# A change to a kernel

A Trainium2 kernel in raw Bass. Each change is traced through the code before it is run; then its result is given, and at the end why.

## The inputs

From the reference program:

~~~python
D_MODEL = 1024
BATCH = 1
SEQ = 256
DEPTH = 2
HEAD_DIM = 64
RMS_EPS = 1e-6
Q_BLOCK = 128
SPARSE_Q_BLOCK = 64
MLA_HEADS = 8
MLA_NOPE = 64
MLA_ROPE = 32
MLA_QK = MLA_NOPE + MLA_ROPE
MLA_V = 64
MLA_Q_RANK = 768
MLA_KV_RANK = 256
ROPE_THETA = 10000.0
MOBA_HEADS = 4
MOBA_BLOCK = 256
MOBA_TOPK = 3
DSA_HEADS = 4
IDX_HEADS = 16
IDX_DIM = 32
DSA_TOPK = 256
D_FF = -(-8 * D_MODEL // (3 * 256)) * 256
IN_WIDTHS = (MLA_Q_RANK, MLA_KV_RANK, MLA_ROPE,
             3 * MOBA_HEADS * HEAD_DIM, 3 * DSA_HEADS * HEAD_DIM,
             IDX_HEADS * IDX_DIM, IDX_DIM, IDX_HEADS, 3 * D_MODEL)
N_IN = sum(IN_WIDTHS)
kernel_name = "hybrid_mla_moba_dsa_gated_block"
_drawn_inputs = setup_inputs
def setup_inputs(seed: int = 0) -> dict:
    key = jax.random.key(seed)
    ks = iter(jax.random.split(key, 32))
    L, D = DEPTH, D_MODEL
    def w(shape, fan_in):
        return jax.random.normal(next(ks), shape, jnp.float32) * fan_in ** -0.5
    def gain(n):
        return 1.0 + 0.02 * jax.random.normal(next(ks), (L, n), jnp.float32)
    return {
        "x": jax.random.normal(next(ks), (BATCH, SEQ, D), jnp.float32),
        "c": jax.random.normal(next(ks), (BATCH, D), jnp.float32),
        "w_ada": w((L, D, 6 * D), D),
        "b_ada": 0.02 * jax.random.normal(next(ks), (L, 6 * D), jnp.float32),
        "norm1": gain(D),
        "w_in": w((L, D, N_IN), D),
        "g_cq": gain(MLA_Q_RANK),
        "w_uq": w((L, MLA_Q_RANK, MLA_HEADS * MLA_QK), MLA_Q_RANK),
        "g_ckv": gain(MLA_KV_RANK),
        "w_ukv": w((L, MLA_KV_RANK, MLA_HEADS * (MLA_NOPE + MLA_V)), MLA_KV_RANK),
        "qn_mla": gain(MLA_QK),
        "kn_mla": gain(MLA_QK),
        "qn_moba": gain(HEAD_DIM),
        "kn_moba": gain(HEAD_DIM),
        "qn_dsa": gain(HEAD_DIM),
        "kn_dsa": gain(HEAD_DIM),
        "w_br_a": w((L, MLA_HEADS * MLA_V, D), MLA_HEADS * MLA_V),
        "w_br_b": w((L, MOBA_HEADS * HEAD_DIM, D), MOBA_HEADS * HEAD_DIM),
        "w_br_c": w((L, DSA_HEADS * HEAD_DIM, D), DSA_HEADS * HEAD_DIM),
        "w_out": w((L, D, D), D),
        "norm2": gain(D),
        "w_gu": w((L, D, 2 * D_FF), D),
        "w_down": w((L, D_FF, D), D_FF),
    }
def setup_inputs(seed=0):
    import zlib
    import numpy as np
    out = dict(_drawn_inputs(seed))
    spreads = {}
    factors = {'g_cq': 8.0,
     'g_ckv': 7.176,
     'qn_mla': 8.0,
     'kn_mla': 8.0,
     'qn_moba': 8.0,
     'kn_moba': 7.447,
     'qn_dsa': 8.0,
     'kn_dsa': 8.0}
    for name, (base, spread) in spreads.items():
        noise = np.random.default_rng([zlib.crc32(name.encode()), seed]).standard_normal(out[name].shape)
        drawn = base * np.exp(spread * noise) if base else spread * noise
        out[name] = __import__('jax').numpy.asarray(drawn.astype(out[name].dtype))
    for name, factor in factors.items():
        out[name] = (out[name] * factor).astype(out[name].dtype)
    return out
~~~

## The kernel

This version passes the check below. Parts that the changes do not touch are left out, as marked.

~~~python
from contextlib import ExitStack
import numpy as np
import concourse.bass as bass
from concourse import mybir
from concourse.bass import ds
F32 = mybir.dt.float32
F32R = mybir.dt.float32r
ALU = mybir.AluOpType
ACT = mybir.ActivationFunctionType
AX_X = mybir.AxisListType.X
P = 128
D = 1024
T = 256
DEPTH = 2
KT = D // P
TT = T // P
# ... lines 17 to 19 left out
A_HEADS, A_NOPE, A_ROPE, A_QK, A_V = 8, 64, 32, 96, 64
Q_RANK, KV_RANK = 768, 256
B_HEADS = C_HEADS = 4
# ... lines 23 to 32 left out
C_G = C_IW + IDX_HEADS
C_BV = C_B + 2 * B_HEADS * HD
C_CV = C_C + 2 * C_HEADS * HD
RING = 3
SLAB = 2048
CHUNKS = 8
# ... lines 39 to 42 left out
S_UKV = S_UQ + 3
S_GATE1 = S_UKV + 1
S_BR = S_GATE1 + 10
S_OUT = S_BR + 4
S_FF = S_OUT + 4
FG = D_FF // 256
NS = S_FF + 3 * FG
# ... lines 50 to 57 left out
ROWS = 48 + 8 + 8 + 6 + 2 + 8
R_N1, R_N2, R_GQ, R_GKV, R_C = 48, 56, 64, 70, 72
K_ID = 0
# ... lines 61 to 66 left out
def constants():
    t = np.zeros((P, K_ALL), np.float32)
    t[:, K_ID:K_ID + P] = np.eye(P)
    for tok in range(TT):
        q = tok * P + np.arange(P)[:, None]
        k = np.arange(P * (tok + 1))[None, :]
        at = tok * P
        t[:, K_CM + at:K_CM + at + k.size] = np.where(k <= q, 0.0, NEG)
        t[:, K_ND + at:K_ND + at + k.size] = np.where(k <= q, -(q - k), NEG)
        half = A_ROPE // 2
# ... lines 77 to 87 left out
    def __init__(self, sem, per_layer, start=0):
        self.sem, self.per_layer, self.start = sem, per_layer, start
    def at(self, l, n):
        return l * self.per_layer + (n + self.start)
class Chain:
    def __init__(self, eng, event, l):
        self.eng, self.event, self.l, self.n = eng, event, l, 0
    def __call__(self, ins):
        ins.then_inc(self.event.sem, 1)
# ... lines 97 to 102 left out
def gate_slab_no(g):
    return S_GATE0 + g if g < 2 else S_GATE1 + g - 2
def gate_bank(g):
    return 4 + g if g < 2 else g % 3 if g < 6 else g % 2
def raw_level(s):
    two = [S_BR + 1, S_BR + 3] + [S_FF + k for k in range(NS - S_FF) if k < 4 or (k < 31 and k % 3 != 1)]
    return 16 * sum(2 if n in two else 1 for n in range(s % RING, s + 1, RING))
HEADS = [("b", h) for h in range(B_HEADS)] + [("a", h) for h in range(A_HEADS)] + [("c", h) for h in range(C_HEADS)]
# ... lines 111 to 118 stand in the diff
          qn_dsa, kn_dsa, w_br_a, w_br_b, w_br_c, w_out, norm2, w_gu, w_down, const, out):
    with ExitStack() as ctx:
        def sb(name, shape, dt=F32):
            return ctx.enter_context(nc.sbuf_tensor(name, shape, dt))
        def event(name, per_layer, start=0):
# ... lines 124 to 127 left out
        x_t = sb("x_t", [P, KT, T])
        h_hi = sb("h_hi", [P, KT, T], F32R)
        h_lo = sb("h_lo", [P, KT, T], F32R)
        proj = sb("proj", [P, TT, C_G])
# ... lines 132 to 135 left out
        acc = sb("acc", [P, 3072])
# ... lines 137 to 143 left out
        rstd = sb("rstd", [P, T])
# ... lines 145 to 152 left out
        eps = small[:, 0:1]
# ... lines 154 to 162 left out
        ss16b = small[:, 64:80]
        qk_t = front[:, 0:16, :]
        pq_t = front[:, 16:20, :]
        own = front[:, 20:32, :].rearrange("p a b -> p (a b)")
# ... lines 167 to 173 stand in the diff
        iq_t = own[:, 2048:3072].rearrange("p (j t) -> p j t", j=4)
        ik_rep = rstd[:, :].rearrange("p (t m) -> p t m", t=TT)
        ada_raw = [front[:, 12 * i:12 * (i + 1), :].rearrange("p a b -> p (a b)") for i in range(2)]
        ada_pro = [qk_t[:, 0:8, :].rearrange("p a b -> p (a b)"), qk_t[:, 8:16, :].rearrange("p a b -> p (a b)"),
                   own[:, 0:2048]]
        vrows = proj[0:ROWS, 0, 2048:2048 + DEPTH * P].rearrange("r (l m) -> r l m", l=DEPTH)
        ident = konst[:, K_ID:K_ID + P]
        causal = konst[:, K_CM:K_CM + P + T]
        neg_dist = konst[:, K_ND:K_ND + P + T]
        k_nope = proj[:, :, 0:1024].rearrange("p t (h e) -> p t h e", h=A_HEADS)[:, :, :, 0:A_NOPE]
        silu_g = [proj[:, 0, 512 * i:512 * (i + 1)] for i in range(2)]
        glu = [proj[:, 1, 512 * i:512 * (i + 1)] for i in range(2)]
        yh, yl = y_hi[:, :, :].rearrange("p a b -> p (a b)"), y_lo[:, :, :].rearrange("p a b -> p (a b)")
        glu_hi = [yh[:, 512 * i:512 * (i + 1)] for i in range(2)]
# ... lines 188 to 193 stand in the diff
        def gate(g):
            if g < 6:
                at = [C_IQ, 1024, C_C][g // 2]
                return proj[:, g % 2, at:at + 512]
            return own[:, (g - 6) * 512:(g - 5) * 512]
        bank = [ctx.enter_context(nc.psum_tensor(f"bank{i}", [P, 512], F32)) for i in range(8)]
# ... lines 200 to 213 left out
        slab_used = event("slab_used", NS, RING)
# ... lines 215 to 222 left out
        hn_done = event("hn_done", 8)
        hhi_done = event("hhi_done", 16)
        hlo_done = event("hlo_done", 8)
# ... lines 226 to 252 left out
        gate_out = event("gate_out", 12)
# ... lines 254 to 267 left out
        p_tp = event("p_tp", NH)
        pt_out = event("pt_out", NH)
        pv_done = event("pv_done", NH)
        y_hi_done = event("y_hi_done", NH // 2)
        y_lo_done = event("y_lo_done", NH // 2)
# ... lines 273 to 281 left out
        dve_chain = event("dve_chain", DVE_LINKS)
# ... lines 283 to 396 left out
        def _(pe):
            pe.wait_ge(konst_in.sem, 16)
            pe.wait_ge(vrows_in.sem, 16 * 6 * DEPTH)
            for l in range(DEPTH):
                last = nc.tensor.transpose(bank[4][:, l * ROWS:(l + 1) * ROWS], vrows[:, l, :], ident[0:ROWS, 0:ROWS])
            last.then_inc(cols_tp.sem, 1)
            pe.wait_ge(x_in.sem, 16)
            for k in range(KT):
                for t in range(TT):
                    at = (k % 2) * T + t * P
                    last = nc.tensor.transpose(bank[k // 2][:, at:at + P], proj[:, t, k * P:(k + 1) * P], ident)
                if k % 2:
                    last.then_inc(x_tp.sem, 1)
            pe.wait_ge(ones_ok.sem, 1)
            pe.sem_inc(slab_used.sem, RING)
            def mod_columns(l, n, mods, used, between=None):
                pe.wait_ge(ada_used.sem, used)
                for j in range(6):
                    b, q = 6 + j // 4, 32 * (j % 4)
                    last = nc.tensor.matmul(bank[b][q:q + 32, :], ones[:, 0:32], acc[:, 512 * j:512 * (j + 1)],
                                            start=True, stop=True)
                last.then_inc(mod_rows.sem, 1)
# ... lines 419 to 423 left out
                for b in range(4):
                    last = nc.tensor.transpose(bank[7][:, 64 * b:64 * (b + 1)],
                                               mod_rows_sb[0:64, 512 + P * b:512 + P * (b + 1)], ident[0:64, 0:64])
                last.then_inc(mod_tp.sem, 1)
            mod_columns(0, 0, 2, KT)
            def slab(l, s0, step=0):
                pe.wait_ge(lo_ready.sem, lo_ready.at(l, step + (s0 + 1)))
# ... lines 431 to 434 left out
            def channel_slab(s0, tiles, first, final):
                slot = s0 % RING
                for o, col, offs, act_hi, act_lo, opens in tiles:
                    for n, off in enumerate(offs):
                        last = passes(o, None, None, w_hi[:, slot, off + col:off + col + P],
                                      w_lo[:, slot, off + col:off + col + P], act_hi[n], act_lo[n],
                                      first and opens and n == 0, final and n == len(offs) - 1)
                return last
            def norm_sums(l, which, b):
                for p in range(4):
                    pe.wait_ge(sq_done.sem, sq_done.at(l, 4 * which + p + 1))
                    for e in range(2):
                        last = nc.tensor.matmul(bank[b][:, 0:T], ones[:, :], norm_pair(p)[:, e * T:(e + 1) * T],
                                                start=(p == 0 and e == 0), stop=(p == 3 and e == 1))
                last.then_inc(ss_done.sem, 1)
            def chunks(l, i, which):
                for cc in which:
                    pe.wait_ge(chunk_out.sem, chunk_out.at(l, 4 * i + (2 * cc + 2 - 4)))
                    for j, (k0, n) in enumerate(KGRP):
                        pe.wait_ge(hlo_done.sem, hlo_done.at(l, (k0 + n + 1) // 2))
                        slab(l, 3 * cc + j, 6 * i)
                        for t in range(TT):
                            for kk in range(n):
                                k = k0 + kk
                                hh, hl = h_hi[:, k, t * P:(t + 1) * P], h_lo[:, k, t * P:(t + 1) * P]
                                wh = w_hi[:, j, kk * CW:(kk + 1) * CW]
                                wl = w_lo[:, j, kk * CW:(kk + 1) * CW]
                                o = bank[2 * cc + t][:, 0:CW]
                                nc.tensor.matmul(o, hh, wh, start=(k == 0), stop=False)
                                nc.tensor.matmul(o, hl, wh, start=False, stop=False)
                                last = nc.tensor.matmul(o, hh, wl, start=False, stop=(k == KT - 1))
                        last.then_inc(slab_used.sem, 1)
            def gate_slab(l, g, tiles=(0, 1)):
                s = gate_slab_no(g)
                slab(l, s)
                if g >= 5:
                    pe.wait_ge(gate_out.sem, gate_out.at(l, g - 2 if g < 8 else g - 1))
                hi, lo = [h_hi[:, k, :] for k in range(KT)], [h_lo[:, k, :] for k in range(KT)]
                last = channel_slab(s, [(bank[gate_bank(g)][:, m * T:(m + 1) * T], m * P, [256 * k for k in range(KT)],
                                         hi, lo, m == 0) for m in tiles], True, True)
                if 1 in tiles:
                    last.then_inc(slab_used.sem, 1)
            def token_slab(l, s, n_k, k0, width, n_chunk, cw, b0, first, final):
                slot = s % RING
                for t in range(TT):
                    for ch in range(n_chunk):
                        for kk in range(n_k):
# ... lines 482 to 487 left out
                            last = nc.tensor.matmul(o, a_hi, w_lo[:, slot, at:at + cw], start=False,
                                                    stop=(final and kk == n_k - 1))
                last.then_inc(slab_used.sem, 1)
            with pe.Fori(0, DEPTH) as l:
# ... lines 492 to 502 left out
                for t in range(TT):
                    last = nc.tensor.transpose(bank[6][:, t * P:(t + 1) * P], ik_rep[:, t, :], ident)
                last.then_inc(idx_tp.sem, 1)
                chunks(l, CHUNKS // 2 - 1, (1,))
                pe.wait_ge(chunk_out.sem, chunk_out.at(l, 2 * CHUNKS))
                for k in range(KT):
                    for t in range(TT):
                        at = (k % 2) * T + t * P
                        last = nc.tensor.transpose(bank[k // 2][:, at:at + P], proj[:, t, k * P:(k + 1) * P], ident)
# ... lines 512 to 534 left out
                for kind, base in ((0, C_C), (1, C_B)):
                    pe.wait_ge(pn_done.sem, pn_done.at(l, kind + 1))
                    for j in range(4):
                        for t in range(TT):
                            at = (j % 2) * T + t * P
                            last = nc.tensor.transpose(bank[4 + 2 * kind + j // 2][:, at:at + P],
                                                       proj[:, t, base + j * P:base + (j + 1) * P], ident)
                    last.then_inc(pair_tp.sem, 1)
# ... lines 543 to 547 left out
                for kind, src in ((0, q_a), (1, k_a)):
# ... lines 549 to 552 left out
                    for h in range(A_HEADS):
                        for t in range(TT):
                            at = (h % 2) * T + t * P
                            m = (t * A_HEADS + h) * A_QK
                            last = nc.tensor.transpose(bank[4 + h // 2][0:A_QK, at:at + P], src[:, m:m + A_QK], ident)
                    last.then_inc(mla_tp.sem, 1)
# ... lines 559 to 571 left out
                    nc.tensor.matmul(b[:, 0:P], q[:, 0:P], k[:, 0:P], start=True, stop=True)
                    nc.tensor.matmul(b[:, P:P + T], q[:, P:T], k[:, :], start=True, stop=True).then_inc(scored.sem, 1)
                def turn_p(n):
                    pe.wait_ge(p_ready.sem, p_ready.at(l, n + 1))
                    if n >= 2:
# ... lines 577 to 583 stand in the diff
                    at = {"a": P * h + A_NOPE, "b": C_BV + HD * h, "c": C_CV + HD * h}[kind]
                    pair = n // 2
                    if n % 2 == 0 and pair >= 2:
                        pe.wait_ge(y_lo_done.sem, y_lo_done.at(l, pair - 1))
                    pe.wait_ge(pt_out.sem, pt_out.at(l, n + 1))
                    r, y = HD * (n % 2), bank[2 + pair % 2]
                    nc.tensor.matmul(y[r:r + HD, 0:T], proj[:, 0, at:at + HD], pt_sb[n % 2][:, 0:T],
                                     start=True, stop=False, skip_group_check=True)
                    nc.tensor.matmul(y[r:r + HD, P:T], proj[:, 1, at:at + HD],
# ... lines 593 to 623 stand in the diff
                    pe.wait_ge(m_lo.sem, m_lo.at(l, 2 * kh + 2))
                    if o == 1:
# ... lines 626 to 635 stand in the diff
                        pe.wait_ge(hlo_done.sem, hlo_done.at(l, 6 + 2 * kg))
                        slab(l, s0 + kg, step)
                        hi, lo = [h_hi[:, 4 * kg + k, :] for k in range(4)], [h_lo[:, 4 * kg + k, :] for k in range(4)]
                        channel_slab(s0 + kg, [(bank[4 + 2 * par + e][:, m * T:(m + 1) * T], 256 * e + m * P,
                                                [512 * k for k in range(4)], hi, lo, m == 0)
                                               for e in range(2) for m in range(2)],
                                     kg == 0, kg == 1).then_inc(slab_used.sem, 1)
                def down(s0, step, par, i, first=False, final=False):
                    pe.wait_ge(glu_lo_done.sem, glu_lo_done.at(l, i + 1))
                    slab(l, s0, step)
                    hi = [glu_hi[par][:, k * T:(k + 1) * T] for k in range(2)]
                    lo = [glu_lo[par][:, k * T:(k + 1) * T] for k in range(2)]
                    channel_slab(s0, [(bank[m // 2][:, (m % 2) * T:(m % 2 + 1) * T], m * P, [0, D], hi, lo, m % 2 == 0)
                                      for m in range(KT)], first, final).then_inc(slab_used.sem, 1)
                gate_up(S_FF, 0, 0, 1)
                gate_up(S_FF + 2, 0, 1, 1)
                down(S_FF + 4, 0, 0, 0, first=True)
                with pe.Fori(0, FF_PAIRS) as b:
                    for e in range(2):
                        gate_up(S_FFL + 3 * e, 6 * b, e, 2 * b + (e + 2))
                        down(S_FFL + 3 * e + 2, 6 * b, (e + 1) % 2, 2 * b + (e + 1))
                gate_up(S_FFE, 0, 0, FG - 1)
# ... lines 658 to 662 left out
            for t in range(TT):
                for k in range(KT):
                    last = nc.tensor.transpose(bank[2 * t + k // 4][:, (k % 4) * P:(k % 4 + 1) * P],
                                               x_t[:, k, t * P:(t + 1) * P], ident)
                    if k % 4 == 3:
                        last.then_inc(out_tp.sem, 1)
        @block.scalar
        def _(act):
            act.sem_inc(chunk_out.sem, 4)
            act.wait_ge(cols_tp.sem, 1)
            nc.scalar.activation(cols[:, :, :].rearrange("p l r -> p (l r)"), bank[4][:, 0:DEPTH * ROWS],
                                 ACT.Copy).then_inc(cols_ok.sem, 1)
            act.wait_ge(cols_ok.sem, 1)
            nc.scalar.activation(cond[:], cols[:, 0, R_C:R_C + KT], ACT.Silu).then_inc(cond_done.sem, 1)
            for b in range(4):
                act.wait_ge(x_tp.sem, b + 1)
                nc.scalar.activation(x_t[:, 2 * b:2 * b + 2, :].rearrange("p a t -> p (a t)"), bank[b][:, :],
                                     ACT.Copy).then_inc(x_done.sem, 2)
            def mod_rows_copy(l, n):
                act.wait_ge(mod_rows.sem, mod_rows.at(l, n))
                nc.scalar.activation(mod_rows_sb[:, 0:512], bank[6][:, :], ACT.Copy).then_inc(mod_rows_out.sem, 1)
# ... lines 684 to 686 left out
            def hi(l, s0):
                hi_loop(l, s0, 0)
            def hi_loop(l, s0, i):
                slot, n = s0 % RING, slab_words(s0)
                act.wait_ge(raw_in[slot].sem, raw_in[slot].at(l, i * (raw_level(s0 + 6) - raw_level(s0)) + raw_level(s0)))
                act.wait_ge(slab_used.sem, slab_used.at(l, 6 * i + (s0 + 1 - RING)))
                nc.scalar.activation(w_hi[:, slot, 0:n], raw[:, slot, 0:n], ACT.Copy).then_inc(hi_ready.sem, 1)
            def norm(l, which):
                for p in range(4):
                    act.wait_ge(x_done.sem, x_done.at(l, 2 * p + 2 + (8 if which else 0) - 8))
# ... lines 697 to 703 stand in the diff
                for p in range(4):
                    act.wait_ge(hn_done.sem, hn_done.at(l, 4 * which + p + 1))
                    for e in range(2):
                        k = 2 * p + e
                        nc.scalar.activation(h_hi[:, k, :], norm_pair(p)[:, e * T:(e + 1) * T], ACT.Identity,
                                             bias=shift[:, k:k + 1], scale=scale[:, k:k + 1]).then_inc(hhi_done.sem, 1)
            def chunks(l, i, which, loop):
                for cc in which:
                    for j in range(3):
                        s = 3 * cc + j + 2
                        hi_loop(l, s, i) if loop else hi(l, 6 * i + s)
                    act.wait_ge(slab_used.sem, slab_used.at(l, 6 * i + 3 * (cc + 1)))
                    for t in range(TT):
                        nc.scalar.activation(proj[:, t, ds((CHUNKS - 1 - cc) * CW - 2 * CW * i, CW)],
                                             bank[2 * cc + t][:, 0:CW], ACT.Copy).then_inc(chunk_out.sem, 1)
            def gate_act(l, g):
                s = gate_slab_no(g)
                act.wait_ge(slab_used.sem, slab_used.at(l, s + 1))
                nc.scalar.activation(gate(g), bank[gate_bank(g)][:, :], ACT.Tanh, scale=0.5).then_inc(gate_out.sem, 1)
            act.wait_ge(zeros_ok.sem, 3)
            with act.Fori(0, DEPTH) as l:
                link = Chain(act, act_chain, l)
# ... lines 726 to 732 left out
                for j in range(2):
                    nc.scalar.activation(iq_t[:, 2 * j:2 * j + 2, :].rearrange("p a t -> p (a t)"), bank[4 + j][:, :],
                                         ACT.Copy).then_inc(iqt_done.sem, 1)
                chunks(l, CHUNKS // 2 - 1, (1,), False)
                act.wait_ge(cq_tp.sem, cq_tp.at(l, 1))
                for k in range(KT):
                    nc.scalar.activation(y_hi[:, k, :], bank[k // 2][:, (k % 2) * T:(k % 2 + 1) * T], ACT.Copy,
                                         scale=pcol[:, R_GQ + k:R_GQ + k + 1]).then_inc(cq_hi.sem, 1)
# ... lines 741 to 758 left out
                for m, n in ((0, Q_RANK), (1, KV_RANK)):
                    nc.scalar.activation(ssc[:, 2 * m:2 * m + 2], ssc[:, 2 * m:2 * m + 2], ACT.Sqrt, bias=eps,
                                         scale=1.0 / n).then_inc(cq_std.sem, 1)
# ... lines 762 to 772 left out
                for t in range(TT):
                    for ch in range(2):
                        at = t * Q_RANK + 384 * ch
                        nc.scalar.activation(q_a[:, at:at + 384], bank[2 * t + ch][:, 0:384], ACT.Copy,
                                             scale=ssc[:, t:t + 1]).then_inc(uq_out.sem, 1)
                act.wait_ge(uq_out.sem, uq_out.at(l, 4))
                for h in range(IDX_HEADS):
# ... lines 780 to 782 left out
                    if h == IDX_HEADS // 2:
                        act.wait_ge(slab_used.sem, slab_used.at(l, S_UKV + 1))
                        for t in range(TT):
                            for ch in range(2):
                                nc.scalar.activation(proj[:, t, 512 * ch:512 * (ch + 1)], bank[2 * t + ch][:, :],
                                                     ACT.Copy, scale=ssc[:, 2 + t:3 + t]).then_inc(ukv_out.sem, 1)
# ... lines 789 to 793 left out
                for kind in range(2):
                    act.wait_ge(pair_tp.sem, pair_tp.at(l, kind + 1))
                    nc.scalar.activation(pq_t[:, 2 * kind:2 * kind + 2, :].rearrange("p a t -> p (a t)"),
                                         bank[4 + 2 * kind][:, :], ACT.Copy).then_inc(pq_out.sem, 1)
# ... lines 798 to 801 left out
                nc.scalar.activation(ss16, ss16, ACT.Sqrt, bias=eps, scale=1.0 / A_QK).then_inc(mstd_done.sem, 1)
# ... lines 803 to 806 left out
                nc.scalar.activation(ss16b, ss16b, ACT.Sqrt, bias=eps, scale=1.0 / A_QK).then_inc(mstd_done.sem, 1)
# ... lines 808 to 810 left out
                for kind in range(2):
                    act.wait_ge(mla_tp.sem, mla_tp.at(l, kind + 1))
                    for b in range(2):
                        m = A_HEADS * kind + 2 * b
                        nc.scalar.activation(qk_t[0:A_QK, m:m + 2, :].rearrange("p a t -> p (a t)"),
                                             bank[4 + b][0:A_QK, :], ACT.Copy).then_inc(mla_out_a.sem, 1)
                    if kind == 0:
                        gate_act(l, 6)
                        hi(l, S_GATE1 + 7)
                gate_act(l, 7)
                def expo(n):
                    kind, h = HEADS[n]
# ... lines 823 to 848 stand in the diff
                    for q in range(2):
                        act.wait_ge(m_done.sem, m_done.at(l, 2 * hf + q + 1))
                        k = 4 * hf + 2 * q
                        nc.scalar.activation(h_hi[:, k:k + 2, :].rearrange("p a t -> p (a t)"),
                                             merged(hf)[:, 512 * q:512 * (q + 1)], ACT.Copy, scale=0.5)\
                            .then_inc(m_hi.sem, 1)
                for s in range(S_OUT + 2, S_FF + 2):
                    hi(l, s)
                norm(l, 1)
                def silu_glu(s_last, step, par, i):
                    act.wait_ge(slab_used.sem, slab_used.at(l, step + (s_last + 1)))
                    nc.scalar.activation(silu_g[par], bank[4 + 2 * par][:, :], ACT.Silu).then_inc(silu_done.sem, 1)
                    act.wait_ge(glu_done.sem, glu_done.at(l, i + 1))
                    nc.scalar.activation(glu_hi[par], glu[par], ACT.Copy).then_inc(glu_hi_done.sem, 1)
# ... lines 863 to 884 left out
        def _(dve):
# ... lines 886 to 903 left out
            link = Chain(dve, dve_pro, 0)
            mod_get(0, 0, mod_a)
            def lo(l, s0, i=0):
                slot, n = s0 % RING, slab_words(s0)
                dve.wait_ge(hi_ready.sem, hi_ready.at(l, 6 * i + (s0 + 1)))
                nc.vector.tensor_tensor(w_lo[:, slot, 0:n], raw[:, slot, 0:n], w_hi[:, slot, 0:n], ALU.subtract)\
                    .then_inc(lo_ready.sem, 1)
            def coefficients(l, which, mod, c0, gain_row):
                link(nc.vector.scalar_tensor_tensor(out=mod[:, 16:24], in0=mod[:, 16:24], scalar=1.0,
                                                    in1=pcol[:, gain_row:gain_row + 8], op0=ALU.add, op1=ALU.mult))
                dve.sem_inc(coef_done.sem, 1)
            def norm(l, which):
                dve.wait_ge(std_done.sem, std_done.at(l, which + 1))
                link(nc.vector.reciprocal(rstd[:], rstd[:]))
                scale, shift = (mod_b[:, 16:24], mod_b[:, 8:16]) if which else (mod_a[:, 16:24], mod_a[:, 8:16])
                def times_rstd(p):
                    nc.vector.tensor_tensor(norm_pair(p).rearrange("p (a t) -> p a t", a=2), x_t[:, 2 * p:2 * p + 2, :],
                                            rstd[:].unsqueeze(1).to_broadcast([P, 2, T]), ALU.mult)\
                        .then_inc(hn_done.sem, 1)
                times_rstd(0)
                times_rstd(1)
                for p in range(4):
# ... lines 926 to 938 stand in the diff
                dve.wait_ge(ada_used.sem, ada_used.at(l, before))
                nc.vector.tensor_copy(cond_now[:], cond[:, ds(2 * i, 2)]).then_inc(cond_ok.sem, 1)
                dve.wait_ge(cond_ok.sem, cond_ok.at(l, n))
            def ada_step(l, m, landed, e):
                dve.wait_ge(ada_in[e].sem, landed)
                dve.wait_ge(ada_used.sem, ada_used.at(l, m))
                nc.vector.scalar_tensor_tensor(out=acc[:], in0=ada_raw[e], scalar=cond_now[:, e:e + 1], in1=acc[:],
                                               op0=ALU.mult, op1=ALU.add).then_inc(ada_used.sem, 1)
            def chunk(l, i, cc):
# ... lines 948 to 950 left out
            with dve.Fori(0, DEPTH) as l:
                link = Chain(dve, dve_chain, l)
# ... lines 953 to 964 left out
                last = CHUNKS // 2 - 1
# ... lines 966 to 996 left out
                half = A_ROPE // 2
# ... lines 998 to 1010 left out
                def pair_norm(kind, base, ss, g0, fac):
# ... lines 1012 to 1015 left out
                    for m in range(2):
                        gm = gains[:, g0 + HD * m:g0 + HD * (m + 1)].unsqueeze(1).unsqueeze(1)\
                            .to_broadcast([P, TT, 4, HD])
                        ins = nc.vector.tensor_tensor(v[:, :, 4 * m:4 * m + 4, :], v[:, :, 4 * m:4 * m + 4, :], gm,
# ... lines 1020 to 1025 left out
                for h in range(IDX_HEADS):
# ... lines 1027 to 1029 left out
                    for t, (c0, c1) in enumerate(((0, P), (P, P + T))):
                        wt = proj[:, t, C_IW + h:C_IW + h + 1]
                        if h == 0:
                            ins = nc.vector.tensor_scalar(score[:, c0:c1], relu_b[h % 4][:, c0:c1], wt, None, ALU.mult)
                        else:
                            ins = nc.vector.scalar_tensor_tensor(out=score[:, c0:c1], in0=relu_b[h % 4][:, c0:c1],
# ... lines 1036 to 1102 left out
                for kind in range(2):
                    dve.wait_ge(mla_tp.sem, mla_tp.at(l, kind + 1))
                    for b in range(2, 4):
                        m = A_HEADS * kind + 2 * b
                        nc.vector.tensor_copy(qk_t[0:A_QK, m:m + 2, :].rearrange("p a t -> p (a t)"),
                                              bank[4 + b][0:A_QK, :]).then_inc(mla_out_d.sem, 1)
                    if kind == 0:
                        lo(l, S_GATE1 + 7)
                def scores_max(n):
                    kind, h = HEADS[n]
# ... lines 1113 to 1123 stand in the diff
                    nc.vector.tensor_scalar(negmax[n % 2], rowmax[n % 2], -slope, None, ALU.mult)\
                        .then_inc(maxed.sem, 1)
                def normalize(n):
# ... lines 1127 to 1147 stand in the diff
                    if n == 11:
# ... lines 1149 to 1155 stand in the diff
                    for q in range(2):
                        nc.vector.scalar_tensor_tensor(out=merged(hf)[:, 512 * q:512 * (q + 1)], in0=gate(2 * hf + q),
                                                       scalar=1.0, in1=bank[banks[0] + q][:, :], op0=ALU.add,
                                                       op1=ALU.mult).then_inc(m_first.sem, 1)
                    dve.wait_ge(m_first.sem, m_first.at(l, 2 * hf + 2))
                    dve.wait_ge(slab_used.sem, slab_used.at(l, S_BR + 2 * hf + 2))
                    for q in range(2):
                        g = 2 * hf + q
                        m_ = merged(hf)[:, 512 * q:512 * (q + 1)]
                        dst = [m_, gate(4 + g), gate(8 + g)]
                        for br in (1, 2):
                            ins = nc.vector.scalar_tensor_tensor(out=dst[br], in0=gate(4 * br + g), scalar=1.0,
# ... lines 1168 to 1171 left out
                        nc.vector.tensor_tensor(m_, m_, dst[2], ALU.add).then_inc(m_done.sem, 1)
                    for q in range(2):
                        k = 4 * hf + 2 * q
                        dve.wait_ge(m_hi.sem, m_hi.at(l, 2 * hf + q + 1))
                        nc.vector.scalar_tensor_tensor(out=h_lo[:, k:k + 2, :].rearrange("p a t -> p (a t)"),
                                                       in0=merged(hf)[:, 512 * q:512 * (q + 1)], scalar=0.5,
                                                       in1=h_hi[:, k:k + 2, :].rearrange("p a t -> p (a t)"),
                                                       op0=ALU.mult, op1=ALU.subtract).then_inc(m_lo.sem, 1)
                lo(l, S_OUT + 2)
                lo(l, S_OUT + 3)
                for ch in range(2):
# ... lines 1183 to 1189 stand in the diff
                def glu_step(par, i):
                    dve.wait_ge(silu_done.sem, silu_done.at(l, i + 1))
                    nc.vector.tensor_tensor(glu[par], silu_g[par], bank[5 + 2 * par][:, :], ALU.mult)\
                        .then_inc(glu_done.sem, 1)
                    dve.wait_ge(glu_hi_done.sem, glu_hi_done.at(l, i + 1))
                    nc.vector.tensor_tensor(glu_lo[par], glu[par], glu_hi[par], ALU.subtract)\
                        .then_inc(glu_lo_done.sem, 1)
                lo(l, S_FF + 2)
                glu_step(0, 0)
                lo(l, S_FF + 3)
# ... lines 1200 to 1219 left out
                dve.wait_ge(slab_used.sem, slab_used.at(l, NS))
                for k in range(KT):
                    nc.vector.scalar_tensor_tensor(out=x_t[:, k, :], in0=bank[k // 2][:, (k % 2) * T:(k % 2 + 1) * T],
                                                   scalar=mod_a[:, k:k + 1], in1=x_t[:, k, :], op0=ALU.mult,
                                                   op1=ALU.add).then_inc(x_done.sem, 1)
# ... lines 1225 to 1238 left out
~~~

## The check

Each version is built for the chip and then run in the instruction-level simulator with its race detector on. The run must end, and the outputs must be finite and agree with the reference within bounds. A version can fail by a data race, a semaphore race, a deadlock, NaN or inf, wrong values, a read of memory that it has not written, or a refusal by the build. The simulator fills memory that was never written with NaN and refuses most reads of bytes that still belong to an earlier tile.

## Change 1, to the kernel above

~~~diff
--- before.py
+++ after.py
@@ -111,8 +111,10 @@
 NH = len(HEADS)
 def head_slope(kind, h):
     return 1.0 if kind == "a" else SLOPES[2 * h + (kind == "c")]
+BR_BANKS = ((4, 6, 2), (0, 2, 4))
 PAIR_Y = [4, 5, 0, 1, 2, 3, 6, 7]
-GATE_AT = {3: 2, 7: 3, 11: 4, 15: 5}
+GATE_STEPS = [1, 3, 5, 8, 10, 12, 15, 18]
+GATE_AT = {GATE_STEPS[2 * i + 1]: 8 + i for i in range(4)}
 DVE_LINKS = 104
 ACT_LINKS = 6
 def build(nc, x, c, w_ada, b_ada, norm1, w_in, g_cq, w_uq, g_ckv, w_ukv, qn_mla, kn_mla, qn_moba, kn_moba,
@@ -167,7 +169,7 @@
         sq = acc[:, 0:1536]
         mod_rows_sb = acc[:, 0:1024]
         relu_b = [acc[:, 1536 + 384 * i:1536 + 384 * (i + 1)] for i in range(4)]
-        p_sb = [acc[:, 1536 + 384 * i:1536 + 384 * (i + 1)] for i in range(2)]
+        p_sb = [acc[:, 384 * i:384 * (i + 1)] for i in range(4)]
         pt_sb = [acc[:, 2304 + 384 * i:2304 + 384 * (i + 1)] for i in range(2)]
         q_a = own[:, 0:1536]
         k_a = own[:, 1536:3072]
@@ -188,6 +190,9 @@
         glu_lo = [yl[:, 512 * i:512 * (i + 1)] for i in range(2)]
         def norm_pair(p):
             at = 1024 + (p % 2) * 512
+            return proj[:, p // 2, at:at + 512]
+        def scaled_pair(p):
+            at = 2048 + (p % 2) * 512
             return proj[:, p // 2, at:at + 512]
         def merged(hf):
             return proj[:, hf, 0:1024]
@@ -577,7 +582,7 @@
                         pe.wait_ge(pt_out.sem, pt_out.at(l, n - 1))
                     for j in range(3):
                         last = nc.tensor.transpose(bank[6 + n % 2][:, j * P:(j + 1) * P],
-                                                   p_sb[n % 2][:, j * P:(j + 1) * P], ident)
+                                                   p_sb[n % 4][:, j * P:(j + 1) * P], ident)
                     last.then_inc(p_tp.sem, 1)
                 def weigh_v(n):
                     kind, h = HEADS[n]
@@ -593,31 +598,34 @@
                                      pt_sb[n % 2][:, T:T + P], start=False, stop=True,
                                      skip_group_check=True).then_inc(pv_done.sem, 1)
                 scores(0)
-                for n in range(NH + 2):
+                for n in range(NH + 3):
                     if n + 1 < NH:
                         scores(n + 1)
-                    if n % 2 and n < NH:
-                        gate_slab(l, 8 + n // 4, (n // 2 % 2,))
-                    if 1 <= n <= NH:
-                        turn_p(n - 1)
-                    if n >= 2:
-                        weigh_v(n - 2)
-                pe.wait_ge(y_lo_done.sem, y_lo_done.at(l, NH // 2))
-                pe.wait_ge(gate_out.sem, gate_out.at(l, 12))
+                    if 2 <= n <= NH + 1:
+                        turn_p(n - 2)
+                    if n >= 3:
+                        weigh_v(n - 3)
+                    if n in GATE_STEPS:
+                        half = GATE_STEPS.index(n)
+                        gate_slab(l, 8 + half // 2, (half % 2,))
                 for hf in range(2):
-                    banks = ((0, 2, 4), (6, 0, 2))[hf]
+                    banks = BR_BANKS[hf]
                     def branch(b0, s, base, k0, n_k, st):
                         hi, lo = [y_hi[:, k0 + k, :] for k in range(n_k)], [y_lo[:, k0 + k, :] for k in range(n_k)]
                         return channel_slab(s, [(bank[b0 + m // 2][:, (m % 2) * T:(m % 2 + 1) * T], m * P,
                                                  [base + 512 * k for k in range(n_k)], hi, lo, m % 2 == 0)
                                                 for m in range(4)], True, True)
                     s = S_BR + 2 * hf
+                    pe.wait_ge(y_lo_done.sem, y_lo_done.at(l, (B_HEADS + A_HEADS) // 2))
+                    if hf:
+                        pe.wait_ge(gate_out.sem, gate_out.at(l, 12))
                     slab(l, s)
                     branch(banks[0], s, 0, 0, 4, True).then_inc(slab_used.sem, 1)
                     slab(l, s + 1)
                     if hf:
                         pe.wait_ge(m_done.sem, m_done.at(l, 2))
                     branch(banks[1], s + 1, 0, 4, 2, True)
+                    pe.wait_ge(y_lo_done.sem, y_lo_done.at(l, NH // 2))
                     branch(banks[2], s + 1, 1024, 6, 2, True).then_inc(slab_used.sem, 1)
                 for o in range(4):
                     kh, ch = o // 2, o % 2
@@ -626,10 +634,10 @@
                         pe.wait_ge(m_first.sem, m_first.at(l, 4))
                     slab(l, S_OUT + o)
                     hi, lo = [h_hi[:, 4 * kh + k, :] for k in range(4)], [h_lo[:, 4 * kh + k, :] for k in range(4)]
-                    channel_slab(S_OUT + o, [(bank[4 + 2 * ch + m // 2][:, (m % 2) * T:(m % 2 + 1) * T], m * P,
+                    channel_slab(S_OUT + o, [(bank[(6, 0)[ch] + m // 2][:, (m % 2) * T:(m % 2 + 1) * T], m * P,
                                               [512 * k for k in range(4)], hi, lo, m % 2 == 0) for m in range(4)],
                                  kh == 0, kh == 1).then_inc(slab_used.sem, 1)
-                norm_sums(l, 1, 0)
+                norm_sums(l, 1, 2)
                 def gate_up(s0, step, par, i):
                     pe.wait_ge(glu_done.sem, glu_done.at(l, i - 1))
                     for kg in range(2):
@@ -697,7 +705,7 @@
                     nc.scalar.activation(norm_pair(p), x_t[:, 2 * p:2 * p + 2, :].rearrange("p a t -> p (a t)"),
                                          ACT.Square).then_inc(sq_done.sem, 1)
                 act.wait_ge(ss_done.sem, ss_done.at(l, which + 1))
-                nc.scalar.activation(rstd[:], bank[0 if which else 4][:, 0:T], ACT.Sqrt, bias=eps, scale=1.0 / D)\
+                nc.scalar.activation(rstd[:], bank[2 if which else 4][:, 0:T], ACT.Sqrt, bias=eps, scale=1.0 / D)\
                     .then_inc(std_done.sem, 1)
                 scale, shift = (mod_b[:, 16:24], mod_b[:, 8:16]) if which else (mod_a[:, 16:24], mod_a[:, 8:16])
                 act.wait_ge(coef_done.sem, coef_done.at(l, which + 1))
@@ -823,26 +831,26 @@
                     slope = head_slope(kind, h)
                     act.wait_ge(maxed.sem, maxed.at(l, n + 1))
                     for t, (c0, c1) in enumerate(((0, P), (P, P + T))):
-                        nc.scalar.activation(p_sb[n % 2][:, c0:c1], p_sb[n % 2][:, c0:c1], ACT.Exp,
+                        nc.scalar.activation(p_sb[n % 4][:, c0:c1], p_sb[n % 4][:, c0:c1], ACT.Exp,
                                              bias=negmax[n % 2][:, t:t + 1], scale=slope,
                                              accum_out=rowsum[n % 2][:, t:t + 1]).then_inc(exped.sem, 1)
-                for n in range(NH + 2):
+                for n in range(NH + 4):
                     if n < NH:
                         expo(n)
-                    if 1 <= n <= NH:
-                        act.wait_ge(p_tp.sem, p_tp.at(l, n))
-                        if n >= 3:
-                            act.wait_ge(pv_done.sem, pv_done.at(l, n - 2))
-                        nc.scalar.activation(pt_sb[(n - 1) % 2], bank[6 + (n - 1) % 2][:, 0:P + T], ACT.Copy)\
+                    if 2 <= n <= NH + 1:
+                        act.wait_ge(p_tp.sem, p_tp.at(l, n - 1))
+                        if n >= 4:
+                            act.wait_ge(pv_done.sem, pv_done.at(l, n - 3))
+                        nc.scalar.activation(pt_sb[n % 2], bank[6 + n % 2][:, 0:P + T], ACT.Copy)\
                             .then_inc(pt_out.sem, 1)
-                    if n >= 3 and n % 2:
-                        pair = (n - 3) // 2
+                    if n >= 5 and n % 2:
+                        pair = (n - 5) // 2
                         act.wait_ge(pv_done.sem, pv_done.at(l, 2 * pair + 2))
                         nc.scalar.activation(y_hi[:, PAIR_Y[pair], :], bank[2 + pair % 2][:, 0:T],
                                              ACT.Copy).then_inc(y_hi_done.sem, 1)
                     if n - 1 in GATE_AT:
-                        hi(l, S_GATE1 + 6 + GATE_AT[n - 1])
-                        gate_act(l, 6 + GATE_AT[n - 1])
+                        hi(l, gate_slab_no(GATE_AT[n - 1]) + 2)
+                        gate_act(l, GATE_AT[n - 1])
                 for hf in range(2):
                     for m in range(2):
                         hi(l, S_BR + 2 + 2 * hf + m)
@@ -926,13 +934,13 @@
                     if p == 2:
                         times_rstd(2)
                         times_rstd(3)
-                    dve.wait_ge(hhi_done.sem, hhi_done.at(l, 8 * which + 2 * p + 2))
                     for e in range(2):
                         k = 2 * p + e
-                        v = norm_pair(p)[:, e * T:(e + 1) * T]
-                        ins = nc.vector.tensor_scalar(v, v, scale[:, k:k + 1], shift[:, k:k + 1], ALU.mult, ALU.add)
+                        ins = nc.vector.tensor_scalar(scaled_pair(p)[:, e * T:(e + 1) * T],
+                                                      norm_pair(p)[:, e * T:(e + 1) * T], scale[:, k:k + 1], shift[:, k:k + 1], ALU.mult, ALU.add)
                         link(ins)
-                    nc.vector.tensor_tensor(h_lo[:, 2 * p:2 * p + 2, :].rearrange("p a t -> p (a t)"), norm_pair(p),
+                    dve.wait_ge(hhi_done.sem, hhi_done.at(l, 8 * which + 2 * p + 2))
+                    nc.vector.tensor_tensor(h_lo[:, 2 * p:2 * p + 2, :].rearrange("p a t -> p (a t)"), scaled_pair(p),
                                             h_hi[:, 2 * p:2 * p + 2, :].rearrange("p a t -> p (a t)"), ALU.subtract)\
                         .then_inc(hlo_done.sem, 1)
             def pick_cond(l, i, n, before):
@@ -1113,11 +1121,11 @@
                     mask = {"a": causal, "b": neg_dist, "c": sel_nd[:]}[kind]
                     slope = head_slope(kind, h)
                     dve.wait_ge(scored.sem, scored.at(l, n + 1))
-                    if n >= 2:
-                        dve.wait_ge(p_tp.sem, p_tp.at(l, n - 1))
+                    if n >= 4:
+                        dve.wait_ge(p_tp.sem, p_tp.at(l, n - 3))
                     apart(dve)
                     for t, (c0, c1) in enumerate(((0, P), (P, P + T))):
-                        nc.vector.tensor_tensor_reduce(p_sb[n % 2][:, c0:c1], bank[4 + n % 2][:, c0:c1], mask[:, c0:c1],
+                        nc.vector.tensor_tensor_reduce(p_sb[n % 4][:, c0:c1], bank[4 + n % 2][:, c0:c1], mask[:, c0:c1],
                                                        1.0, NEG, ALU.add, ALU.max, rowmax[n % 2][:, t:t + 1])\
                             .then_inc(ttr_done.sem, 1)
                     dve.wait_ge(ttr_done.sem, ttr_done.at(l, 2 * n + 2))
@@ -1127,21 +1135,21 @@
                     dve.wait_ge(exped.sem, exped.at(l, 2 * n + 2))
                     link(nc.vector.reciprocal(rinv[n % 2], rowsum[n % 2]))
                     for t, (c0, c1) in enumerate(((0, P), (P, P + T))):
-                        ins = nc.vector.tensor_scalar(p_sb[n % 2][:, c0:c1], p_sb[n % 2][:, c0:c1],
+                        ins = nc.vector.tensor_scalar(p_sb[n % 4][:, c0:c1], p_sb[n % 4][:, c0:c1],
                                                       rinv[n % 2][:, t:t + 1], None, ALU.mult)
                     ins.then_inc(p_ready.sem, 1)
-                for n in range(NH + 2):
+                for n in range(NH + 4):
                     if n < NH:
                         scores_max(n)
                     if 1 <= n <= NH:
                         normalize(n - 1)
-                    if n >= 3 and n % 2:
-                        pair = (n - 3) // 2
+                    if n >= 5 and n % 2:
+                        pair = (n - 5) // 2
                         dve.wait_ge(y_hi_done.sem, y_hi_done.at(l, pair + 1))
                         nc.vector.tensor_tensor(y_lo[:, PAIR_Y[pair], :], bank[2 + pair % 2][:, 0:T],
                                                 y_hi[:, PAIR_Y[pair], :], ALU.subtract).then_inc(y_lo_done.sem, 1)
                     if n - 1 in GATE_AT:
-                        lo(l, S_GATE1 + 6 + GATE_AT[n - 1])
+                        lo(l, gate_slab_no(GATE_AT[n - 1]) + 2)
                     for step in range(2 * n, 2 * n + 2) if n < 5 else range(n + 5, n + 6):
                         if step < 16:
                             top_keys(step // 8, 1)
@@ -1149,7 +1157,7 @@
                         link(nc.vector.tensor_scalar(score[:], score[:], TAKEN / 2, NEG, ALU.is_ge, ALU.mult))
                         link(nc.vector.tensor_tensor(sel_nd[:], score[:], neg_dist, ALU.add))
                 for hf in range(2):
-                    banks = ((0, 2, 4), (6, 0, 2))[hf]
+                    banks = BR_BANKS[hf]
                     for m in range(2):
                         lo(l, S_BR + 2 + 2 * hf + m)
                     dve.wait_ge(slab_used.sem, slab_used.at(l, S_BR + 2 * hf + 1))
@@ -1183,7 +1191,7 @@
                     lo(l, S_OUT + 4 + ch)
                     dve.wait_ge(slab_used.sem, slab_used.at(l, S_OUT + 3 + ch))
                     for k in range(4 * ch, 4 * ch + 4):
-                        nc.vector.scalar_tensor_tensor(out=x_t[:, k, :], in0=bank[4 + k // 2][:, (k % 2) * T:(k % 2 + 1) * T],
+                        nc.vector.scalar_tensor_tensor(out=x_t[:, k, :], in0=bank[(6, 0)[ch] + k // 2 % 2][:, (k % 2) * T:(k % 2 + 1) * T],
                                                        scalar=mod_b[:, k:k + 1], in1=x_t[:, k, :], op0=ALU.mult,
                                                        op1=ALU.add).then_inc(x_done.sem, 1)
                 norm(l, 1)
~~~

### Trace

1. The hunks, in order.
- Constants: `BR_BANKS`, `GATE_STEPS`, and `GATE_AT`, which becomes {3:8, 8:9, 12:10, 18:11}.
- `p_sb`: four slots at acc 0:1536, formerly two from acc 1536.
- `scaled_pair(p)`: new view, proj columns 2048:3072.
- PE `turn_p`: slot `n % 4`.
- PE attention loop: 19 trips, turn and weigh one trip later, gate halves at `GATE_STEPS`; branch waits and banks change.
- PE output: banks 6,7 and 0,1. `norm_sums(l, 1, 2)`.
- ACT norm: Sqrt reads bank 2.
- ACT attention: `p_sb[n % 4]`, 20 trips, pt and y copies later, gate numbers rewritten.
- DVE norm: the multiply-add goes to `scaled_pair`, and the `hhi_done` wait moves below it.
- DVE attention: slots, `p_tp` wait, 20 trips, y_lo later, `lo` numbers.
- DVE merge and residual banks.

2. Gate numbering. For g=8, `gate_slab_no(8)+2` = S_GATE1+8, the old S_GATE1+6+2. For g=11 it is S_GATE1+11 = S_BR+1, again as before. PE halves: gate 8 at n=1,3; gate 9 at 5,8; gate 10 at 10,12; gate 11 at 15,18. ACT and DVE serve them at n=4, 9, 13, 19, and `range(NH + 4)` reaches 19. Each `hi` needs the slab three back: S_GATE1+8 needs gate 7; S_GATE1+9 needs gate 8 (PE n=3); S_BR needs gate 9 (n=8); S_BR+1 needs gate 10 (n=12). All lie earlier, so the numbering holds.

3. Does the deeper pipeline reuse a `p_sb` slot early? `scores_max(4)` writes slot 0 after `p_tp.at(l, 1)`, which is turn_p(0), issued at PE n=2. `scores_max(15)` waits for 12, turn_p(11), the previous user of slot 3. `rowmax`, `negmax` and `rowsum` keep two slots: `normalize(n-2)` has waited on `exped` before `scores_max(n)`. ACT's expo(n) waits on `maxed`, raised after the linked reciprocal of n-2. The slots are safe.

4. pt and y. At ACT n=4 the tile is 2, slot 0, and `pv_done.at(l, 1)` frees tile 0. At n=17 the tile is 15, slot 1, with `pv_done` 14. weigh_v(15) at PE n=18 waits for `pt_out` 16, raised at ACT n=17. Pair 0 is evacuated at n=5 and pair 7 at n=19. weigh_v(4) at PE n=7 needs `y_lo_done` 1, raised at DVE n=5. No cycle appears: scores(n+1) precedes the turn, and each consumer trails its producer.

5. Acc overlap. `p_sb` now lies over `sq` and `mod_rows_sb` instead of `relu_b[0:2]`. The uses of `sq`, and most of the modulation code, are in omitted lines. The printed `ada_step` writes all of acc under `ada_used`; its position relative to attention is omitted. No conflict can be asserted from this.

6. Branch waits. The removed waits are `y_lo_done` 8 and `gate_out` 12. The first branch reads y 0..3, which are pairs 2..5, and the second reads 4,5, pairs 0,1; both are covered by `y_lo_done` 6. The third reads 6,7 after the wait for 8. Banks for hf=0: 4,5 were last read by scores_max(15), covered by `p_ready` 16; 6,7 by `pt_out` 16; 2,3 by `y_lo_done` 8. The DVE reads gates 8,9 through `slab_used`, and PE waited for `gate_out` 10 in gate_slab(11), so gates 0..9 are finished. For hf=1, `gate_out` 12 covers banks 0,1 and gates 10,11; `m_done` 2 covers 2,3 and 4,5.

7. Output banks. o=0 opens 6,7 after `m_lo` 2; o=1 opens 0,1 after `m_first` 4, whose reads are banks 0,1. Residual: ch=0 reads 6,6,7,7 and ch=1 reads 0,0,1,1, matching. The norm sum uses bank 2, free after `m_lo` 4, and ACT reads bank 2. The `down` writes to banks 0..3 come behind `hlo_done`, and so behind the Sqrt. These agree.

8. `scaled_pair` space. Columns 2048:3072 lie inside `proj`; at the start they held `vrows`, read through `cols_tp` long before. Does the first chunk copy, at column 7*394 = 2758, overwrite a pair still being read? That copy waits for `slab_used` 3, and the PE's third group waits for `hlo_done` 4, so all the subtractions are done. At the second norm the gates there are already consumed. The operands are SBUF fp32 on VectorE with [P,1] scalars, which is legal. The link count stays at two per pair.

9. The moved wait in DVE norm. Before, `hhi_done.at(8 * which + 2 * p + 2)` stood between `times_rstd(p)` and the multiply-add. ACT raises `hhi_done` only after `hn_done.at(l, 4 * which + p + 1)`, so that wait also proved DVE's own write of `norm_pair(p)` complete. Now, for p=0, DVE issues `times_rstd(0)` (writes `norm_pair(0)`, raises `hn_done`), `times_rstd(1)`, and then `tensor_scalar(scaled_pair(0)..., norm_pair(0)[:, 0:256], ...)`. Nothing waits on `hn_done`: source line 925 is the loop head, and 926 onward is the hunk. At p=2, `times_rstd(2)` and `times_rstd(3)` are again followed directly by the read of `norm_pair(2)`.

10. Does something else close this? The last link before `times_rstd(0)` is the reciprocal, which precedes the write. The link on the multiply-add comes after the read. `std_done` and `coef_done` are also earlier. Only queue order remains. The Trainium skill's Vector engine page says the DRAIN does not make a same-engine read-after-write safe; it measured one intervening DVE operation as removing staleness, which may give right numbers here because `times_rstd(1)` lies between, but that is no semaphore order. Several other printed same-engine dependencies carry a wait on their own event: `ttr_done` before `negmax`, `cond_ok` before `cond_now`, `m_first` before the merge, `link` around the reciprocals.

11. The subtraction still has both inputs: link covers `scaled_pair`, and the moved `hhi_done` covers `h_hi`. Only the `norm_pair` read is bare.

12. Weighing. Banks, slots, gates and trip counts close. The unordered write and read of `norm_pair(0)` occur at the first norm of layer 0, on every schedule, before attention. Numbers would probably be right, so the forecast is a report by the race detector. The doubt is whether it counts an in-order pair one instruction apart as ordered.

Verdict before the run: it fails with a data race (chance of passing: 23 in 100).

### Result

The version failed with a data race.

~~~text
RaceCondition: Single-core race (core 0)
READ(proj) without proper synchronization with prior op WRITE(proj) which is DVE instruction #17, but this READ is only synchronized with DVE instructions through #16.
Prior Instruction I-4671 : DVE TensorTensor wait:S[dve_chain]>=R[DVE_tmp_4668] out=[dt.float32@proj_set+1024:[[6304, 128], [1, 512]]] in=[dt.float32@x_t_set:[[2048, 128], [1, 512]], dt.float32@rstd_set:[[256, 128], [0, 2], [1, 256]]] op=AluOpType.mult  update:S[hn_done]++1
Current Instruction I-4673 : DVE TensorScalarPtr out=[dt.float32@proj_set+2048:[[6304, 128], [1, 256]]] in=[dt.float32@proj_set+1024:[[6304, 128], [1, 256]], dt.float32@mod_a_set+16:[[24, 128], [1, 1]], dt.float32@mod_a_set+8:[[24, 128], [1, 1]]] op0=AluOpType.mult reverse0=False op1=AluOpType.add reverse1=False apply_transpose=False is_tensor_scalar_addr=False is_scalar_tensor_tensor=False is_tensor_tensor_scan=False negate_second_output=False  update:S[dve_chain]++1
~~~

## Trying a fix

Step 9 found it: I-4671 is `times_rstd(0)`, instruction #17, raising `hn_done`; I-4673 reads `norm_pair(0)` synchronized only through #16. Supply the `hn_done` wait before each multiply-add; restoring the `hhi_done` wait there would undo the intended overlap with ACT.

~~~diff
--- before.py
+++ after.py
@@ -935,4 +935,5 @@
                         times_rstd(2)
                         times_rstd(3)
+                    dve.wait_ge(hn_done.sem, hn_done.at(l, 4 * which + p + 1))
                     for e in range(2):
                         k = 2 * p + e
~~~

Each pair's count, `4 * which + p + 1`, is the one ACT already waits for, and DVE has issued that increment before its own wait, so no deadlock arises. Later `hn_done` increments come from the same queue, after those counted. No event total changes. The remaining risk is a fault that the early stop hid, above all omitted uses of acc under the moved `p_sb`; the printed attention and bank orders close. Chance of passing: 80 in 100.

The patched version passed the check.

The run confirms that the report is gone and that no other fault shows in the check; the patched version was not run on a chip. The patch cures the fault: each multiply-add read now follows the completion of DVE's write of its pair. It gives up only DVE's freedom to start that read before the write has completed, and keeps the later `hhi_done` wait. The moved `p_sb` was tested only together with the other hunks.

## Why change 1 failed

The rule comes from the checker: a read of bytes that an earlier instruction of the same engine wrote needs an order with that write, from a wait or an explicit drain, and queue order does not supply one. The old `hhi_done` wait gave that order through ACT, which had itself waited on `hn_done`.

The Trainium skill's Vector engine page agrees that DRAIN does not make such a read safe, but reports that one intervening DVE operation removed the staleness it measured. One intervenes here, so harm on a chip is unsettled.

The trace in hindsight. The forecast of a data race was right. Step 9 decided it, and step 10 ruled out the remaining links. Steps 10 and 11 lean on the body of `Chain`, which is partly left out; the message's `dve_chain` wait on I-4671 supports the reading. Step 5 could not be closed from printed lines, but the patched version keeps `p_sb` over acc 0:1536 and passed, so the check found no conflict there. Step 12's doubt is settled: the checker does not count queue order with one instruction between as order.

To carry over. When a wait is moved below an instruction on VectorE, list every write that the wait proved complete, including the engine's own earlier write acknowledged through another engine, and check that each read of those bytes left above it still has an order with the write, from a wait, direct or through another engine, or from an explicit drain.
